# A change to a kernel

A Trainium2 kernel in Tile for eight cores. Each change is traced through the code before it is run; then its result is given, and at the end why.

## The inputs

From the reference program:

~~~python
D_MODEL = 1024
BATCH = 1
SEQ = 2048
DEPTH = 1
GRID_W = 64
CTX_LEN = 256
MLA_HEADS = 8
MLA_NOPE = 64
MLA_ROPE = 32
MLA_V = 64
Q_LORA = 256
KV_LORA = 128
MLA_WIDTH = MLA_HEADS * MLA_V
NA_HEADS = 8
NA_DIM = 64
NA_KR = 8
NA_KC = 16
NA_WIDTH = NA_HEADS * NA_DIM
ROPE_THETA = 10000.0
Q_BLOCK = 128
EPS = 1e-6
KV_SPLITS = (KV_LORA, MLA_ROPE, NA_WIDTH, NA_WIDTH)
Q_SPLITS = (Q_LORA, MLA_WIDTH, NA_WIDTH, NA_WIDTH, D_MODEL, D_MODEL)
KV_COLS = KV_LORA + MLA_ROPE + 2 * NA_WIDTH
IN_WIDTH = KV_COLS + Q_LORA + MLA_WIDTH + 2 * NA_WIDTH + 2 * D_MODEL
kernel_name = "hybrid_mla_natten_gated_dit_layer"
_drawn_inputs = setup_float32
def setup_float32(seed: int = 0) -> dict:
    key = jax.random.key(0)
    ks = jax.random.split(key, 20)
    n = jax.random.normal
    D = D_MODEL
    return {
        "x": n(ks[0], (BATCH, SEQ, D), jnp.float32),
        "c": n(ks[1], (BATCH, D), jnp.float32),
        "ctx": n(ks[2], (BATCH, CTX_LEN, D), jnp.float32),
        "c_ctx": n(ks[3], (D,), jnp.float32),
        "w_mod": n(ks[4], (DEPTH, D, 3 * D), jnp.float32) * (0.5 * D ** -0.5),
        "b_mod": n(ks[5], (DEPTH, 3 * D), jnp.float32) * 0.01,
        "norm_g": 1.0 + 0.05 * n(ks[6], (DEPTH, D), jnp.float32),
        "w_in": n(ks[7], (DEPTH, D, IN_WIDTH), jnp.float32) * D ** -0.5,
        "g_cq": 1.0 + 0.05 * n(ks[8], (DEPTH, Q_LORA), jnp.float32),
        "w_uq": n(ks[9], (DEPTH, Q_LORA, MLA_HEADS * (MLA_NOPE + MLA_ROPE)), jnp.float32) * Q_LORA ** -0.5,
        "g_ckv": 1.0 + 0.05 * n(ks[10], (DEPTH, KV_LORA), jnp.float32),
        "w_ukv": n(ks[11], (DEPTH, KV_LORA, MLA_HEADS * (MLA_NOPE + MLA_V)), jnp.float32) * KV_LORA ** -0.5,
        "rpb": 0.02 * n(ks[12], (DEPTH, NA_HEADS, 2 * NA_KR - 1, 2 * NA_KC - 1), jnp.float32),
        "w_oa": n(ks[13], (DEPTH, MLA_WIDTH, D), jnp.float32) * MLA_WIDTH ** -0.5,
        "w_ob": n(ks[14], (DEPTH, NA_WIDTH, D), jnp.float32) * NA_WIDTH ** -0.5,
        "w_out": n(ks[15], (DEPTH, D, D), jnp.float32) * D ** -0.5,
        "final_g": 1.0 + 0.05 * n(ks[16], (D,), jnp.float32),
    }
def setup_float32(seed=0):
    import zlib
    import numpy as np
    out = dict(_drawn_inputs(seed))
    spreads = {}
    factors = {'ctx': 6.11,
     'c_ctx': 2.781,
     'b_mod': 8.0,
     'norm_g': 8.0,
     'g_cq': 8.0,
     'w_uq': 6.605,
     'g_ckv': 8.0,
     'rpb': 64.0}
    for name, (base, spread) in spreads.items():
        noise = np.random.default_rng([zlib.crc32(name.encode()), seed]).standard_normal(out[name].shape)
        drawn = base * np.exp(spread * noise) if base else spread * noise
        out[name] = __import__('jax').numpy.asarray(drawn.astype(out[name].dtype))
    for name, factor in factors.items():
        out[name] = (out[name] * factor).astype(out[name].dtype)
    return out
def setup_inputs():
    return {k: jnp.asarray(v).astype(jnp.bfloat16) for k, v in setup_float32(0).items()}
~~~

## The kernel

This version passes the check below.

~~~python
import contextlib
import ml_dtypes
import numpy as np
import concourse.bass as bass
import concourse.tile as tile
from concourse import mybir
from concourse.libnrt import PhysicalAddress, get_dma_mask_from_physical, logical_to_physical_core_id
F32, F16, BF = mybir.dt.float32, mybir.dt.float16, mybir.dt.bfloat16
AX = mybir.AxisListType
OP = mybir.AluOpType
AF = mybir.ActivationFunctionType
G8 = [list(range(8))]
ALL = ("core_a", "core_b", "hbm")
NEG = -1.0e30
C_CKV, C_KB, C_VB, C_CQ, C_ZA, C_QB, C_ZB, C_GA, C_GB = 0, 160, 672, 1184, 1440, 1952, 2464, 2976, 4000
def input_shard_spec():
    return {
        "x": (None, ALL, None),
        "ctx": (None, ALL, None),
        "w_mod": (None, None, ALL),
        "b_mod": (None, ALL),
        "rpb": (None, ALL, None, None),
    }
def to_rank0(logical, node):
    src = logical_to_physical_core_id(logical, node, trn_type="TRN2")
    dst = logical_to_physical_core_id(logical - logical % 8, node, trn_type="TRN2")
    return PhysicalAddress.from_phys(dst), get_dma_mask_from_physical(src, dst)
def rope_tables():
    kt = np.zeros((8, 64, 288), np.float32)
    qt = np.zeros((8, 128, 2, 256), np.float32)
    freqs = 10000.0 ** (-np.arange(8, dtype=np.float64) / 8)
    sc = 96.0 ** -0.5
    for r in range(8):
        t = r * 256 + np.arange(256)
        pos = np.stack([t // 64, t % 64])
        for p in range(32):
            h, b, j = p // 16, (p % 16) // 8, p % 8
            ang = (pos[h].astype(np.float32) * np.float32(freqs[j])).astype(np.float64)
            c, s = np.cos(ang), np.sin(ang) * (-1.0 if b == 0 else 1.0)
            kt[r, p, :256], kt[r, 32 + p, :256] = c, s
            kt[r, p, 256:] = 1.0
            for g in range(4):
                qt[r, g * 32 + p, 0], qt[r, g * 32 + p, 1] = c * sc, s * sc
    return kt, qt
def toeplitz_selector():
    e = np.zeros((32, 64, 64), np.float32)
    for kc in range(64):
        for w in range(64):
            o = kc - w + 15
            if 0 <= o < 31:
                e[o, kc, w] = 1.0
    return e
def column_mask():
    w = np.arange(64)
    c0 = np.clip(w - 8, 0, 48)
    kc = np.arange(64)
    ok = (kc[None, :] >= c0[:, None]) & (kc[None, :] < c0[:, None] + 16)
    return np.where(ok, 0.0, NEG).astype(np.float32)
def kernel(tc: tile.TileContext, ins: dict, outs: list) -> None:
    nc = tc.nc
    pid = nc.sync.partition_id()
    rk_np, rq_np = rope_tables()
    ropek_d = nc.inline_tensor(rk_np, name="rope_k")
    ropeq_d = nc.inline_tensor(rq_np, name="rope_q")
    sel_d = nc.inline_tensor(toeplitz_selector().astype(ml_dtypes.bfloat16), name="toep_sel")
    mask_d = nc.inline_tensor(column_mask(), name="col_mask")
    id16_d = nc.inline_tensor(np.eye(128, dtype=np.float16), name="ident16")
    idbf_d = nc.inline_tensor(np.eye(128).astype(ml_dtypes.bfloat16), name="identbf")
    w_in = ins["w_in"][0].rearrange("(k p) c -> p k c", p=128)
    def weave(*streams):
        units = []
        for si, (lst, lo, hi) in enumerate(streams):
            n = len(lst)
            units += [(lo + (hi - lo) * (i + 0.5) / n, si, i, f) for i, f in enumerate(lst)]
        for u in sorted(units, key=lambda u: u[:3]):
            u[3]()
    with contextlib.ExitStack() as es:
        ms = contextlib.ExitStack()
        EN = mybir.EngineType
        ms.enter_context(tc.manual_schedule(engines={EN.PE, EN.Pool, EN.Activation, EN.DVE}))
        cst = es.enter_context(tc.sbuf_pool(name="cst", bufs=1))
        w8 = es.enter_context(tc.sbuf_pool(name="w8", bufs=8))
        act = es.enter_context(tc.sbuf_pool(name="act", bufs=1))
        dr = es.enter_context(tc.tile_pool(name="dr", bufs=1, space=bass.MemoryType.DRAM))
        xtmp = es.enter_context(tc.sbuf_pool(name="xtmp", bufs=1))
        early = contextlib.ExitStack()
        wp = early.enter_context(tc.sbuf_pool(name="wp", bufs=1))
        tmp = wp
        ps_f = es.enter_context(tc.psum_pool(name="ps_f", bufs=5))
        ps_t = es.enter_context(tc.psum_pool(name="ps_t", bufs=2))
        ps_o = es.enter_context(tc.psum_pool(name="ps_o", bufs=1))
        def fill(shape, dt=F32):
            return ps_f.tile(shape, dt, name="f", tag="f")
        def side(shape, dt=F32):
            return ps_t.tile(shape, dt, name="st", tag="t")
        def after(dma, other):
            tc.add_manual_dep(
                dma.ins, other.ins.name,
                mybir.DependencyInfo(mybir.DependencyClass.Sync, mybir.DependencyReason.DATA), reason="DMA turn")
        turn = []
        def queued(d, dep=None):
            if dep is not None:
                after(d, dep)
            if len(turn) >= 3:
                after(d, turn[-3])
            turn.append(d)
        def loadw(name, c0, n, pool=None, dep=None):
            t = wp.tile([128, 8, n], BF, name=name) if pool is None else pool.tile([128, 8, n], BF, name="w8", tag="w8")
            for h in range(0, 8, 4):
                queued(nc.sync.dma_start(out=t[:, h : h + 4, :], in_=w_in[:, h : h + 4, c0 : c0 + n]), dep)
            return t
        sm = cst.tile([16, 128], BF, name="sm")
        sv = cst.tile([11, 128], BF, name="sv")
        sg = cst.tile([3, 128], BF, name="sg")
        idbf = cst.tile([128, 128], BF, name="idbf")
        id16 = cst.tile([128, 128], F16, name="id16")
        xt = act.tile([128, 2, 1024], BF, name="xt")
        ct = wp.tile([32, 1024], BF, name="ct")
        wm = wp.tile([128, 8, 384], BF, name="wm")
        rpbs = cst.tile([15, 31], BF, name="rpbs")
        sel = wp.tile([32, 64, 64], BF, name="sel")
        cmask = cst.tile([64, 64], F32, name="cmask")
        def row(ap):
            return ap.rearrange("(r f) -> r f", f=128)
        wmv = ins["w_mod"][0].rearrange("(k p) c -> p k c", p=128)
        epst = cst.tile([128, 1], F32, name="epst")
        nc.vector.memset(epst[:], 1e-6)
        pre = cst.tile([128, 2], F32, name="pre")
        nc.sync.dma_start(out=xt[:, 0, :], in_=ins["x"][0, 0:128, :])
        nc.scalar.dma_start(out=xt[:, 1, :], in_=ins["x"][0, 128:256, :])
        nc.gpsimd.dma_start(out=sm[0:8, :], in_=row(ins["c"][0]))
        nc.sync.dma_start(out=idbf[:], in_=idbf_d[:, :])
        nc.gpsimd.dma_start(out=sm[8:16, :], in_=row(ins["c_ctx"][:]))
        nc.scalar.dma_start(out=id16[:], in_=id16_d[:, :])
        nc.scalar.activation(pre[:, 1:2], epst[:], AF.Tanh)
        nc.sync.dma_start(out=wm[:, 0:4, :], in_=wmv[:, 0:4, :])
        nc.sync.dma_start(out=ct[:], in_=ins["ctx"][0])
        nc.sync.dma_start(out=wm[:, 4:8, :], in_=wmv[:, 4:8, :])
        nc.gpsimd.dma_start(out=sv[0:8, :], in_=row(ins["norm_g"][0]))
        nc.gpsimd.dma_start(out=sv[8:11, :], in_=row(ins["b_mod"][0]))
        nc.gpsimd.dma_start(out=sg[0:2, :], in_=row(ins["g_cq"][0]))
        nc.gpsimd.dma_start(out=sg[2:3, :], in_=row(ins["g_ckv"][0]))
        Wckv = loadw("Wckv", C_CKV, 160)
        ones_bf = cst.tile([128, 512], BF, name="ones_bf")
        nc.vector.memset(ones_bf[:], 1.0)
        ones16 = cst.tile([128, 128], F16, name="ones16")
        nc.vector.memset(ones16[:], 1.0)
        mhalf = cst.tile([128, 3], F32, name="mhalf")
        nc.vector.memset(mhalf[:], -0.5)
        ssq = cst.tile([128, 3], F32, name="ssq")
        nc.vector.memset(ssq[:], 1.0)
        qT = act.tile([128, 2048], F16, name="qT")
        kT = act.tile([128, 2048], F16, name="kT")
        kTc = act.tile([128, 256], F16, name="kTc")
        V = act.tile([128, 18, 65], BF, name="V")
        nc.vector.memset(V[:, :, 64:65], 2.0)
        rpbT = cst.tile([32, 15], BF, name="rpbT")
        nc.vector.memset(rpbT[:], 0.0)
        for t in (kTc, kT, qT):
            nc.vector.memset(t[96:128, :], 0.0)
        for t in (kTc, kT):
            nc.gpsimd.memset(t[96:97, :], 256.0)
        def warm(n):
            p = fill([128, 512])
            for i in range(n):
                nc.tensor.matmul(p[:], ones_bf[:, 0:128], ones_bf[:], start=True, stop=True)
        warm(7)
        smp = side([128, 16], BF)
        nc.tensor.transpose(smp[:], sm[:], idbf[0:16, 0:16])
        warm(4)
        junk = wp.tile([128, 1024], BF, name="junk")
        junk2 = wp.tile([128, 1024], BF, name="junk2")
        th = cst.tile([128, 16], F32, name="th")
        sil = cst.tile([128, 16], F32, name="sil")
        sch = cst.tile([128, 2, 16], F16, name="sch")
        nc.scalar.activation(junk[:], xt[:, 0, :], AF.Square, accum_out=ssq[:, 0:1])
        nc.scalar.activation(th[:], smp[:], AF.Tanh, scale=0.5)
        nc.vector.tensor_tensor_reduce(
            junk2[:], xt[:, 1, :], xt[:, 1, :], 1.0, 0.0, OP.mult, OP.add, ssq[:, 1:2])
        rstd = cst.tile([128, 3], F32, name="rstd")
        nc.vector.tensor_scalar(rstd[:, 0:2], ssq[:, 0:2], 1.0 / 1024, 1e-6, OP.mult, OP.add)
        nc.gpsimd.tensor_tensor(rstd[:, 0:2], rstd[:, 0:2], mhalf[:, 0:2], op=OP.pow)
        nc.vector.scalar_tensor_tensor(sil[:], th[:], 1.0, smp[:], OP.add, OP.mult)
        nc.vector.tensor_scalar(sch[:, 0, :], sil[:], 0.5, None, op0=OP.mult)
        nc.vector.scalar_tensor_tensor(sch[:, 1, :], sil[:], 0.5, sch[:, 0, :], OP.mult, OP.subtract)
        scv = sch[:].rearrange("p l (s k) -> p l s k", s=2)
        nc.scalar.activation(junk[0:32, :], ct[:], AF.Square, accum_out=ssq[0:32, 2:3])
        smt = cst.tile([128, 14], F32, name="smt")
        dg = cst.tile([128, 3, 128], F16, name="dg")
        mps = side([128, 3, 2, 2])
        for k in range(8):
            for j in range(3):
                nc.tensor.matmul(
                    mps[:, j, :, :], wm[:, k, j * 128 : (j + 1) * 128], scv[:, :, :, k], start=(k == 0 and j == 0),
                    stop=(k == 7), skip_group_check=True)
        svp = fill([128, 11], BF)
        nc.tensor.transpose(svp[:], sv[:], idbf[0:11, 0:11])
        rstc = cst.tile([128, 1], F32, name="rstc")
        nc.vector.tensor_scalar(rstc[:], ssq[:, 2:3], 1.0 / 1024, 1e-6, OP.mult, OP.add)
        for t in range(2):
            nc.vector.tensor_scalar(dg[:, t, :], id16[:], rstd[:, t : t + 1], None, op0=OP.mult)
        nc.vector.tensor_copy(smt[:, 0:11], svp[:])
        modl = cst.tile([128, 3, 2], F32, name="modl")
        nc.vector.tensor_reduce(modl[:], mps[:].rearrange("p j l s -> p j s l"), axis=AX.X, op=OP.add)
        nc.vector.tensor_tensor(
            modl[:], modl[:], smt[:, 8:11].unsqueeze(2).to_broadcast([128, 3, 2]), op=OP.add
        )
        ma = cst.tile([128, 8, 6], F32, name="ma")
        with tc.collective(replica_groups=G8, shared_outs=[ma[:]], sems=1) as cc:
            inc = cc.remote_dma_broadcast_einops(
                ma[:], modl[:].rearrange("p j s -> p (j s)"), remote_sem=cc.sems[0], repeat="R p c -> S p R c"
            )
            mod_sent = cc.last_trigger
            cc.wait_inc(cc.sems[0], inc, acquire=[ma[:]])
        nc.gpsimd.tensor_tensor(rstc[:], rstc[:], mhalf[:, 2:3], op=OP.pow)
        nc.vector.tensor_scalar(dg[:, 2, :], id16[:], rstc[:], None, op0=OP.mult)
        cxp = side([128, 8, 32])
        xps = []
        for k in range(0, 8, 2):
            p = fill([128, 2, 256])
            for j in range(2):
                kc = slice((k + j) * 128, (k + j + 1) * 128)
                for t in range(2):
                    nc.tensor.matmul(
                        p[:, j, t * 128 : (t + 1) * 128], xt[:, t, kc], dg[:, t, :], start=True, stop=True
                    )
                xps.append(p[:, j, :])
        for k in range(8):
            nc.tensor.matmul(cxp[:, k, :], ct[:, k * 128 : (k + 1) * 128], dg[0:32, 2, 0:32], start=True, stop=True)
        sgp = side([128, 3], BF)
        nc.tensor.transpose(sgp[:], sg[:], idbf[0:3, 0:3])
        nc.vector.tensor_copy(smt[:, 11:14], sgp[:])
        warm(4)
        mav = ma[:].rearrange("p r (j s) -> p (r j) s", s=2)
        sa = cst.tile([128, 2, 8], F32, name="sa")
        ss_ = cst.tile([128, 2, 8], F32, name="ss_")
        nc.vector.scalar_tensor_tensor(
            sa[:],
            mav[:, 8:16, :].rearrange("p k s -> p s k"),
            1.0,
            smt[:, 0:8].unsqueeze(1).to_broadcast([128, 2, 8]),
            OP.add,
            OP.mult,
        )
        nc.vector.tensor_copy(ss_[:], mav[:, 0:8, :].rearrange("p k s -> p s k"))
        hT = act.tile([128, 8, 288], F16, name="hT")
        cxs = wp.tile([128, 8, 32], F32, name="cxs")
        def evac(kk, on_dve):
            if on_dve:
                nc.vector.tensor_scalar(
                    hT[:, kk, 0:256], xps[kk], sa[:, 0, kk : kk + 1], ss_[:, 0, kk : kk + 1], OP.mult, OP.add)
            else:
                nc.scalar.activation(
                    hT[:, kk, 0:256], xps[kk], AF.Identity, scale=sa[:, 0, kk : kk + 1], bias=ss_[:, 0, kk : kk + 1])
        nc.vector.tensor_tensor(cxs[:], cxp[:], sa[:, 1, :].unsqueeze(2).to_broadcast([128, 8, 32]), op=OP.mult)
        nc.gpsimd.tensor_tensor(
            hT[:, :, 256:288], cxs[:], ss_[:, 1, :].unsqueeze(2).to_broadcast([128, 8, 32]), op=OP.add)
        for kk in range(8):
            evac(kk, kk % 2 == 1)
        nc.scalar.activation(pre[:, 0:1], epst[:], AF.Ln)
        Wcq = loadw("Wcq", C_CQ, 256, dep=mod_sent)
        rpk = wp.tile([64, 288], F32, name="rpk")
        queued(nc.sync.dma_start(
            out=rpk[:], in_=ropek_d[bass.ds(pid, 1), :, :].rearrange("o p t -> (o p) t")), mod_sent)
        Wkb = loadw("Wkb", C_KB, 512, w8, mod_sent)
        wuqs = wp.tile([128, 2, 8, 96], BF, name="wuqs")
        queued(nc.sync.dma_start(
            out=wuqs[:], in_=ins["w_uq"][0].rearrange("(k p) (h c) -> p k h c", p=128, h=8)), mod_sent)
        wukv = wp.tile([128, 8, 128], BF, name="wukv")
        queued(nc.sync.dma_start(out=wukv[:], in_=ins["w_ukv"][0].rearrange("p (h c) -> p h c", h=8)), mod_sent)
        rpq = wp.tile([128, 2, 256], F32, name="rpq")
        queued(nc.sync.dma_start(
            out=rpq[:], in_=ropeq_d[bass.ds(pid, 1), :, :, :].rearrange("o p a t -> (o p) a t")), mod_sent)
        for t, d in ((rpbs, ins["rpb"][0, 0]), (sel, sel_d[:, :, :]), (cmask, mask_d[:, :])):
            queued(nc.sync.dma_start(out=t[:], in_=d), mod_sent)
        Wqb = loadw("Wqb", C_QB, 512, w8, mod_sent)
        Wvb = loadw("Wvb", C_VB, 512, w8, mod_sent)
        wkr = wp.tile([128, 8, 64], BF, name="wkr")
        nc.gpsimd.tensor_copy(wkr[:, :, 0:32], Wckv[:, :, 128:160])
        for hh in range(2):
            for b in range(2):
                o = hh * 16 + b * 8
                i = hh * 16 + (1 - b) * 8
                nc.gpsimd.tensor_copy(wkr[:, :, 32 + o : 40 + o], Wckv[:, :, 128 + i : 136 + i])
        wuq = wp.tile([128, 2, 1024], BF, name="wuq")
        for k in range(2):
            rv_ = wuq[:, k, 512:768].rearrange("p (h c) -> p h c", h=8)
            nc.gpsimd.tensor_copy(rv_, wuqs[:, k, :, 64:96])
            pv_ = wuq[:, k, 768:1024].rearrange("p (h c) -> p h c", h=8)
            for hh in range(2):
                for b in range(2):
                    o = hh * 16 + b * 8
                    i = hh * 16 + (1 - b) * 8
                    nc.gpsimd.tensor_copy(pv_[:, :, o : o + 8], wuqs[:, k, :, 64 + i : 72 + i])
        for k in range(2):
            nc.gpsimd.tensor_copy(
                wuq[:, k, 0:512].rearrange("p (h c) -> p h c", h=8), wuqs[:, k, :, 0:64])
        def proj(out_ap, W, c0, n, ntok):
            for k in range(8):
                nc.tensor.matmul(out_ap, W[:, k, c0 : c0 + n], hT[:, k, 0:ntok], start=(k == 0), stop=(k == 7))
        kbs = wp.tile([64, 8, 288], F16, name="kbs")
        qbs = wp.tile([64, 8, 256], F16, name="qbs")
        def na_proj(W, dst, n, c):
            p = fill([128, 512])
            proj(p[:, 0:n], W, c * 128, 128, n)
            scl = 0.125 if n == 256 else 1.0
            return lambda: (
                nc.scalar.activation(dst[:, 2 * c, :], p[0:64, 0:n], AF.Copy, scale=scl),
                nc.vector.tensor_scalar(dst[:, 2 * c + 1, :], p[64:128, 0:n], scl, None, op0=OP.mult),
            )
        sq = wp.tile([128, 3, 288], BF, name="sq")
        rk = wp.tile([128, 288], F32, name="rk")
        rq = wp.tile([128, 256], F32, name="rq")
        ckn = wp.tile([128, 288], F16, name="ckn")
        cqn = wp.tile([128, 2, 256], F16, name="cqn")
        ksend = wp.tile([96, 8, 288], F16, name="ksend")
        qsend = wp.tile([96, 8, 256], F16, name="qsend")
        kr1 = wp.tile([32, 288], F32, name="kr1")
        kr2 = wp.tile([32, 288], F32, name="kr2")
        ckp, krp, cqv = fill([128, 512]), fill([128, 512]), fill([128, 2, 256])
        proj(ckp[:, 0:288], Wckv, 0, 128, 288)
        nc.scalar.activation(sq[:, 0, :], ckp[:, 0:288], AF.Square)
        for j in range(2):
            proj(cqv[:, j, :], Wcq, j * 128, 128, 256)
        nc.scalar.activation(sq[:, 1:3, 0:256], cqv[:], AF.Square)
        nrm, nrq = side([128, 512]), side([128, 512])
        nc.tensor.matmul(nrm[:, 0:288], ones_bf[:, 0:128], sq[:, 0, :], start=True, stop=True)
        nc.scalar.activation(rk[:], nrm[:, 0:288], AF.Ln, scale=1.0 / 128, bias=epst[:])
        proj(krp[0:64, 0:288], wkr, 0, 64, 288)
        for j in range(2):
            nc.tensor.matmul(nrq[:, 0:256], ones_bf[:, 0:128], sq[:, 1 + j, 0:256], start=(j == 0), stop=(j == 1))
        nc.scalar.activation(rq[:], nrq[:, 0:256], AF.Ln, scale=1.0 / 256, bias=epst[:])
        nc.scalar.activation(rk[:], rk[:], AF.Exp, scale=-0.5)
        nc.scalar.activation(rq[:], rq[:], AF.Exp, scale=-0.5)
        nc.vector.tensor_tensor(kr1[:], krp[0:32, 0:288], rpk[0:32, :], op=OP.mult)
        nc.vector.tensor_tensor(kr2[:], krp[32:64, 0:288], rpk[32:64, :], op=OP.mult)
        nc.vector.tensor_tensor(kr1[:], kr1[:], kr2[:], op=OP.add)
        nc.vector.tensor_copy(ksend[64:96, :, :], kr1[:].unsqueeze(1).to_broadcast([32, 8, 288]))
        na_proj(Wkb, kbs, 288, 0)()
        e1 = na_proj(Wkb, kbs, 288, 1)
        nc.vector.scalar_tensor_tensor(ckn[:], ckp[:, 0:288], smt[:, 13:14], rk[:], OP.mult, OP.mult)
        for j in range(2):
            nc.vector.scalar_tensor_tensor(
                cqn[:, j, :], cqv[:, j, :], smt[:, 11 + j : 12 + j], rq[:], OP.mult, OP.mult)
        e1()
        e2 = na_proj(Wkb, kbs, 288, 2)
        e2()
        na_proj(Wkb, kbs, 288, 3)()
        rpbT_p = side([31, 15], BF)
        nc.tensor.transpose(rpbT_p[:], rpbs[:], idbf[0:15, 0:15])
        nc.vector.tensor_copy(rpbT[0:31, :], rpbT_p[:])
        SCL = float(96.0 ** -0.5)
        def upq(c0):
            p = fill([128, 2, 256])
            for j in range(2):
                for k in range(2):
                    nc.tensor.matmul(
                        p[:, j, :], wuq[:, k, c0 + j * 128 : c0 + j * 128 + 128], cqn[:, k, :], start=(k == 0), stop=(k == 1))
            return p
        def upk(h):
            p = fill([128, 512])
            for e in range(2):
                nc.tensor.matmul(
                    p[e * 64 : e * 64 + 64, 0:288], wukv[:, h + e, 0:64], ckn[:], start=True, stop=True)
            nc.scalar.copy(ksend[0:64, h, :], p[0:64, 0:288])
            nc.vector.tensor_copy(ksend[0:64, h + 1, :], p[64:128, 0:288])
        q1 = wp.tile([128, 2, 256], F32, name="q1")
        q2 = wp.tile([128, 2, 256], F32, name="q2")
        for h in range(0, 4, 2):
            upk(h)
        for i, (c0, qq) in enumerate(((512, q1), (768, q2))):
            nc.vector.tensor_tensor(
                qq[:], upq(c0)[:], rpq[:, i, :].unsqueeze(1).to_broadcast([128, 2, 256]), op=OP.mult)
        qe = qsend[:].rearrange("p (c e) t -> p c e t", e=2)
        q4 = qsend[:].rearrange("p (c e) t -> p c e t", e=4)
        for c in range(2):
            pn = upq(c * 256)
            for e in range(2):
                nc.scalar.activation(
                    qe[0:64, 2 * c : 2 * c + 2, e, :], pn[e * 64 : e * 64 + 64, :, :], AF.Copy, scale=SCL)
        for e in range(4):
            es_ = slice(e * 32, e * 32 + 32)
            (nc.gpsimd if e == 0 else nc.vector).tensor_tensor(q4[64:96, :, e, :], q1[es_, :, :], q2[es_, :, :], op=OP.add)
        for h in range(4, 8, 2):
            upk(h)
        tb2 = wp.tile([128, 14, 64], BF, name="tb2")
        def toep(hf):
            bp = fill([64, 32, 16])
            for kc in range(32):
                nc.tensor.matmul(bp[:, kc, 0:15], sel[:, hf * 32 + kc, :], rpbT[:], start=True, stop=True)
            cs = slice(hf * 32, hf * 32 + 32)
            def evac_():
                for par in range(2):
                    d0 = 1 - par
                    nc.vector.tensor_tensor(
                        tb2[par * 64 : par * 64 + 64, :, cs], bp[:, :, d0 : d0 + 14].rearrange("p c d -> p d c"),
                        cmask[:, cs].unsqueeze(1).to_broadcast([64, 14, 32]), op=OP.add)
            return evac_
        bt0 = toep(0)
        with tc.collective(replica_groups=G8, shared_outs=[qT[:], kT[:], kTc[:]], sems=1) as cc:
            s = cc.sems[0]
            n = cc.remote_dma_broadcast_einops(
                kT[0:96, :].rearrange("p (r t) -> p r t", r=8), ksend[:, :, 0:256], remote_sem=s,
                rearrange="R p S t -> S p R t")
            n += cc.remote_dma_broadcast_einops(
                kTc[0:96, :].rearrange("p (r t) -> p r t", r=8), ksend[:, :, 256:288], remote_sem=s,
                rearrange="R p S t -> S p R t")
            for qd in range(4):
                n += cc.remote_dma_broadcast_einops(
                    qT[0:96, qd * 512 : (qd + 1) * 512].rearrange("p (r t) -> p r t", r=8),
                    qsend[:, :, qd * 64 : (qd + 1) * 64], remote_sem=s,
                    rearrange="R p S t -> S p R t")
            x1_sent = cc.last_trigger
            cc.wait_inc(s, n, acquire=[qT[:], kT[:], kTc[:]])
        Wza = loadw("Wza", C_ZA, 512, w8, x1_sent)
        Wzb = loadw("Wzb", C_ZB, 512, w8, x1_sent)
        Wgb = [loadw("Wgb", C_GB + j * 512, 512, w8, x1_sent) for j in range(2)]
        Wga = [loadw("Wga", C_GA, 512, w8, x1_sent)]
        vsend = wp.tile([128, 3, 8, 64], BF, name="vsend")
        vbs = wp.tile([128, 3, 8, 64], BF, name="vbs")
        def v_lat(t):
            n = 128 if t < 2 else 32
            vp = fill([128, 512])
            nc.tensor.matmul(vp[0:n, :], ckn[:, t * 128 : t * 128 + n], wukv[:, :, 64:128], start=True, stop=True)
            nc.scalar.copy(vsend[0:n, t, :, :], vp[0:n, :].rearrange("p (h f) -> p h f", h=8))
        def v_nb(t):
            vp = fill([128, 512])
            if t == 2:
                for k in range(8):
                    for j in range(4):
                        nc.tensor.matmul(
                            vp[j * 32 : j * 32 + 32, 0:128], hT[:, k, 256:288], Wvb[:, k, j * 128 : j * 128 + 128],
                            start=(k == 0), stop=(k == 7), tile_position=(0, j * 32))
                for j in range(4):
                    nc.scalar.copy(
                        vbs[0:32, 2, 2 * j : 2 * j + 2, :],
                        vp[j * 32 : j * 32 + 32, 0:128].rearrange("p (h f) -> p h f", h=2))
                return
            for k in range(8):
                nc.tensor.matmul(
                    vp[:], hT[:, k, t * 128 : t * 128 + 128], Wvb[:, k, :], start=(k == 0), stop=(k == 7))
            nc.scalar.copy(vbs[:, t, :, :], vp[:].rearrange("p (h f) -> p h f", h=8))
        for t in range(3):
            v_lat(t)
        na_proj(Wqb, qbs, 256, 0)()
        bt0()
        for c in range(1, 4):
            na_proj(Wqb, qbs, 256, c)()
        toep(1)()
        NV = [640, 512, 512, 512, 512]
        J0 = [2, 6, 4, 2, 0]
        btab = []
        def build_tables():
            for v in range(5):
                nr = NV[v] // 64
                t = cst.tile([128, NV[v] + 256], BF, name=f"btab{v}")
                nc.gpsimd.memset(t[:, NV[v] :], 0.0)
                tv = t[:, 0 : NV[v]].rearrange("p (r c) -> p r c", c=64)
                if v == 0:
                    nc.gpsimd.memset(tv[:, 8:10, :], NEG)
                    nc.gpsimd.tensor_copy(tv[:, 1:8, :], tb2[:, 3:10, :])
                    nc.gpsimd.memset(tv[64:128, 0, :], NEG)
                    nc.gpsimd.tensor_copy(tv[0:64, 0, :], tb2[0:64, 2, :])
                    nc.gpsimd.tensor_copy(tv[64:128, 8, :], tb2[64:128, 10, :])
                else:
                    nc.gpsimd.tensor_copy(tv[:, :, :], tb2[:, J0[v] : J0[v] + nr, :])
                btab.append(t)
        kbT2 = act.tile([128, 2048], F16, name="kbT")
        qbT2 = act.tile([128, 2048], F16, name="qbT")
        kbTc2 = act.tile([128, 256], F16, name="kbTc")
        kbT, qbT, kbTc = kbT2[0:64, :], qbT2[0:64, :], kbTc2[0:64, :]
        Vn = act.tile([128, 18, 64], BF, name="Vn")
        vcd = dr.tile([8, 32, 64], BF, name="vcd")
        vnd = dr.tile([8, 32, 64], BF, name="vnd")
        vv = V[:, 0:16, 0:64].rearrange("p (r a) f -> p r a f", a=2)
        vnv = Vn[:, 0:16, :].rearrange("p (r a) f -> p r a f", a=2)
        mla = {}
        mark = {}
        def s_stream(qd):
            cols = qT[:, qd * 512 : (qd + 1) * 512]
            mx = xtmp.tile([128, 4, 5], F32, name="mxa", bufs=2)
            mla[qd] = [mx, None, None]
            def main(i, o):
                s = fill([128, 512])
                nc.tensor.matmul(
                    s[:], cols[:, i * 128 : (i + 1) * 128], kT[:, o * 512 : o * 512 + 512], start=True, stop=True)
                nc.vector.tensor_reduce(mx[:, i, o : o + 1], s[:], axis=AX.X, op=OP.max)
            def ctxp(i2):
                s = fill([128, 512])
                for j in range(2):
                    i = i2 * 2 + j
                    nc.tensor.matmul(
                        s[:, j * 256 : j * 256 + 256], cols[:, i * 128 : (i + 1) * 128], kTc[:, :], start=True, stop=True)
                nc.vector.tensor_reduce(
                    mx[:, i2 * 2 : i2 * 2 + 2, 4], s[:].rearrange("p (i k) -> p i k", i=2), axis=AX.X, op=OP.max)
            us = [lambda i=i, o=o: main(i, o) for i in range(4) for o in range(4)]
            us += [lambda i2=i2: ctxp(i2) for i2 in range(2)]
            return us
        s0 = s_stream(0)
        weave((s0[:9], 0.0, 1.0), ([lambda t=t: v_nb(t) for t in range(3)], 0.0, 1.0))
        outs2 = [V[:], vcd[:], qbT, kbT, kbTc, Vn[:], vnd[:]]
        with tc.collective(replica_groups=G8, shared_outs=outs2, sems=1) as cc:
            s = cc.sems[0]
            n = cc.remote_dma_broadcast_einops(
                kbT.rearrange("p (r t) -> p r t", r=8), kbs[:, :, 0:256], remote_sem=s,
                rearrange="R p S t -> S p R t")
            n += cc.remote_dma_broadcast_einops(
                kbTc.rearrange("p (r t) -> p r t", r=8), kbs[:, :, 256:288], remote_sem=s,
                rearrange="R p S t -> S p R t")
            n += cc.remote_dma_broadcast_einops(
                qbT.rearrange("p (r t) -> p r t", r=8), qbs[:], remote_sem=s,
                rearrange="R p S t -> S p R t")
            n += cc.remote_dma_broadcast_einops(
                vv, vsend[:, 0:2, :, :], remote_sem=s, rearrange="R p a S f -> S p R a f")
            n += cc.remote_dma_broadcast_einops(
                vcd[:], vsend[0:32, 2, :, :], remote_sem=s, rearrange="R t S f -> S R t f")
            n += cc.remote_dma_broadcast_einops(
                vnv, vbs[:, 0:2, :, :], remote_sem=s, rearrange="R p a S f -> S p R a f")
            n += cc.remote_dma_broadcast_einops(
                vnd[:], vbs[0:32, 2, :, :], remote_sem=s, rearrange="R t S f -> S R t f")
            x2_sent = cc.last_trigger
            build_tables()
            cc.wait_inc(s, n, acquire=outs2)
        nc.gpsimd.dma_start(
            out=V[:, 16:18, 0:64], in_=vcd[:].rearrange("r t f -> (r t) f").rearrange("(a p) f -> p a f", p=128))
        nc.gpsimd.dma_start(
            out=Vn[:, 16:18, :], in_=vnd[:].rearrange("r t f -> (r t) f").rearrange("(a p) f -> p a f", p=128))
        for t in (qbT2, kbT2, kbTc2):
            queued(nc.sync.dma_start(out=t[64:128, :], in_=t[0:64, :]))
        early.close()
        late = es.enter_context(tc.sbuf_pool(name="late", bufs=1, reuse_waits="tile"))
        tmp = es.enter_context(tc.sbuf_pool(name="tmp", bufs=2, reuse_waits="tile"))
        Wga.append(loadw("Wga", C_GA + 512, 512, w8))
        def loadrows(ap):
            t = w8.tile([128, 4, 1024], BF, name="w8", tag="w8")
            for h in range(2):
                queued(nc.sync.dma_start(
                    out=t[:, 2 * h : 2 * h + 2, :], in_=ap[h * 256 : h * 256 + 256, :].rearrange("(k p) c -> p k c", p=128)))
            return t
        wout = [loadrows(ins["w_out"][0, j * 512 : (j + 1) * 512, :]) for j in range(2)]
        wob = loadrows(ins["w_ob"][0])
        woa = loadrows(ins["w_oa"][0])
        fg = cst.tile([128, 512], BF, name="fg")
        for h in range(2):
            queued(nc.sync.dma_start(
                out=fg[h * 64 : h * 64 + 64, :],
                in_=ins["final_g"][h * 512 : h * 512 + 512].unsqueeze(0).to_broadcast([64, 512])))
        half = cst.tile([128, 128], F32, name="half")
        for a in range(2):
            for b in range(2):
                nc.gpsimd.tensor_copy(
                    half[a * 64 : a * 64 + 64, b * 64 : b * 64 + 64], id16[a * 64 : a * 64 + 64, a * 64 : a * 64 + 64])
        szT = late.tile([128, 2, 4, 256], BF, name="szT")
        tg = late.tile([128, 2, 8, 256], F16, name="tg")
        zlate = []
        def gate_z(br, W, c):
            p = fill([128, 2, 256])
            for j in range(2):
                proj(p[:, j, :], W, (c * 2 + j) * 128, 128, 256)
            tz = tmp.tile([128, 512], F32, name="tz", bufs=1)
            pf = p[:].rearrange("p a f -> p (a f)")
            nc.scalar.activation(tz[:], pf, AF.Tanh, scale=0.5)
            zlate.append(lambda: nc.vector.scalar_tensor_tensor(
                szT[:, br, c * 2 : c * 2 + 2, :].rearrange("p a f -> p (a f)"), tz[:], 1.0, pf, OP.add, OP.mult))
        def gate_g(br, W, c):
            p = fill([128, 2, 256])
            for j in range(2):
                proj(p[:, j, :], W[c // 2], ((c % 2) * 2 + j) * 128, 128, 256)
            nc.scalar.activation(
                tg[:, br, c * 2 : c * 2 + 2, :].rearrange("p a f -> p (a f)"),
                p[:].rearrange("p a f -> p (a f)"), AF.Tanh, scale=0.5)
        gbc = cst.tile([128, 1024], F32, name="gbc")
        gd = tmp.tile([128, 8, 128], F16, name="gd", bufs=1)
        gh = cst.tile([128, 8], F32, name="gh")
        nc.gpsimd.tensor_scalar(gh[:], mav[:, 16:24, 0], 0.5, None, op0=OP.mult)
        nc.gpsimd.tensor_tensor(
            gd[:], id16[:].unsqueeze(1).to_broadcast([128, 8, 128]),
            gh[:].unsqueeze(2).to_broadcast([128, 8, 128]), op=OP.mult)
        def gate_bc(hf):
            gp = fill([128, 512])
            for j in range(4):
                nc.tensor.matmul(gp[:, j * 128 : (j + 1) * 128], ones16[:], gd[:, hf * 4 + j, :], start=True, stop=True)
            nc.scalar.copy(gbc[:, hf * 512 : hf * 512 + 512], gp[:])
        def gate_fold(i):
            hs = slice((i % 2) * 512, (i % 2) * 512 + 512)
            w = wout[i // 8][:, (i // 2) % 4, hs]
            nc.gpsimd.tensor_tensor(w, w, gbc[:, hs], op=OP.mult)
        osA = act.tile([64, 4, 8, 64], BF, name="osA")
        orA = act.tile([64, 4, 8, 64], BF, name="orA")
        osB = act.tile([128, 2, 8, 64], BF, name="osB")
        orB = act.tile([128, 2, 8, 64], BF, name="orB")
        yB = late.tile([128, 8, 256], BF, name="yB")
        na = {}
        def na_geom(i):
            R, c = i % 8, i // 8
            p_ = 2 * R + c
            var = {0: 1, 1: 2, 14: 3, 15: 4}.get(p_, 0)
            t0 = {0: 0, 1: 0, 14: 12, 15: 12}.get(p_, p_ - 2)
            return R, c, p_, var, t0, NV[var]
        def na_s(i, part):
            if part == 0:
                for e in range(2):
                    na[i + e] = [fill([128, 512]), None]
            else:
                for e in range(2):
                    na[i + e][1] = fill([128, 512])
            for e in range(2):
                R, c, p_, var, t0, nw = na_geom(i + e)
                hp = slice(e * 64, e * 64 + 64)
                q, k, kc = qbT2[hp, p_ * 128 : (p_ + 1) * 128], kbT2[hp, :], kbTc2[hp, :]
                sA, sB = na[i + e][:2]
                if part == 0:
                    nc.tensor.matmul(sA[:], q, k[:, t0 * 128 : t0 * 128 + 512], start=True, stop=True)
                    continue
                if nw > 512:
                    nc.tensor.matmul(sB[:, 0:128], q, k[:, t0 * 128 + 512 : t0 * 128 + 640], start=True, stop=True)
                nc.tensor.matmul(sB[:, nw - 512 : nw - 256], q, kc, start=True, stop=True)
            for e in range(2):
                R, c, p_, var, t0, nw = na_geom(i + e)
                n = nw + 256
                if part == 0:
                    lg = tmp.tile([128, 896], F32, name="lg", bufs=3)
                    mx = tmp.tile([128, 2], F32, name="mx", bufs=3)
                    nc.vector.tensor_tensor_reduce(
                        lg[:, 0:512], na[i + e][0][:], btab[var][:, 0:512], 1.0, -3.0e38, OP.add, OP.max, mx[:, 0:1])
                    na[i + e] += [lg, mx]
                    continue
                sA, sB, lg, mx = na[i + e]
                nc.vector.tensor_tensor_reduce(
                    lg[:, 512:n], sB[:, 0 : n - 512], btab[var][:, 512:n], 1.0, mx[:, 0:1], OP.add, OP.max, mx[:, 1:2])
                nm = tmp.tile([128, 1], F32, name="nm", bufs=3)
                nc.vector.tensor_scalar(nm[:], mx[:, 1:2], -1.0, None, op0=OP.mult)
                na[i + e] = [lg, nm]
        def na_e(i):
            n = na_geom(i)[5] + 256
            lg, nm = na[i]
            pr = tmp.tile([128, 896], BF, name="pr", bufs=3)
            rs = tmp.tile([128, 1], F32, name="rs", bufs=5)
            nc.scalar.activation(pr[:, 0:n], lg[:, 0:n], AF.Exp, bias=nm[:], accum_out=rs[:])
            na[i] = [pr, rs]
        def na_t(i):
            R, c, p_, var, t0, nw = na_geom(i)
            pr, rs = na[i]
            nt = nw // 128
            tp = fill([128, 7, 128], BF)
            for j in range(nt + 2):
                nc.tensor.transpose(tp[:, j, :], pr[:, j * 128 : (j + 1) * 128], idbf[:])
            pt = tmp.tile([128, 7, 128], BF, name="pt")
            nc.scalar.copy(pt[:, 0 : nt + 2, :], tp[:, 0 : nt + 2, :])
            na[i] = [pt, rs]
        def na_v(i):
            R, c, p_, var, t0, nw = na_geom(i)
            pt, rs = na.pop(i)
            nt = nw // 128
            on = fill([128, 64])
            for j in range(nt + 2):
                vt = t0 + j if j < nt else 16 + j - nt
                nc.tensor.matmul(on[:], pt[:, j, :], Vn[:, vt, :], start=(j == 0), stop=(j == nt + 1))
            ri = tmp.tile([128, 1], F32, name="ri")
            nc.vector.reciprocal(ri[:], rs[:])
            nc.vector.tensor_scalar(osB[:, c, R, :], on[:], ri[:], 0.5, OP.mult, OP.mult)
        def na_stream(lo, hi):
            us = []
            def unit(f, i):
                if lo <= i < hi:
                    us.append(lambda: f(i))
            for i in range(lo, hi + 4, 2):
                unit(lambda i: na_s(i, 0), i)
                unit(na_v, i - 4)
                unit(na_t, i - 2)
                unit(lambda i: na_s(i, 1), i)
                unit(na_v, i - 3)
                unit(na_t, i - 1)
                unit(na_e, i)
                unit(na_e, i + 1)
            return us
        def fin(qd):
            mx = mla[qd][0]
            m1 = tmp.tile([128, 4], F32, name="m1")
            nc.vector.tensor_reduce(m1[:], mx[:], axis=AX.X, op=OP.max)
            m16 = tmp.tile([128, 4], F16, name="m16")
            nc.vector.tensor_scalar(m16[:], m1[:], -1.0 / 256, None, op0=OP.mult)
            mt = fill([128, 512])
            for i in range(4):
                nc.tensor.matmul(
                    mt[:, i * 128 : (i + 1) * 128], m16[:, i : i + 1].to_broadcast([128, 128]), id16[:],
                    start=True, stop=True)
            nc.vector.tensor_copy(qT[96:97, qd * 512 : (qd + 1) * 512], mt[96:97, :])
        def t_stream(qd):
            cols = qT[:, qd * 512 : (qd + 1) * 512]
            st_ = {}
            def score(kt):
                st = side([128, 512])
                lk = kT[:, kt * 128 : (kt + 1) * 128] if kt < 16 else kTc[:, (kt - 16) * 128 : (kt - 15) * 128]
                nc.tensor.matmul(st[:], lk, cols, start=True, stop=True)
                pt = tmp.tile([128, 512], BF, name="pta", bufs=4)
                nc.scalar.activation(pt[:], st[:], AF.Exp)
                st_[kt] = pt
            def value(kt):
                if kt == 0:
                    mla[qd][1] = ps_o.tile([128, 4, 65], F32, name="oacc", tag="o")
                o_ = mla[qd][1]
                pt = st_.pop(kt)
                for i in range(4):
                    nc.tensor.matmul(
                        o_[:, i, :], pt[:, i * 128 : (i + 1) * 128], V[:, kt, :],
                        start=(kt == 0 and i == 0), stop=(kt == 17), skip_group_check=True)
                if kt == 17:
                    ri = tmp.tile([128, 4], F32, name="ria")
                    nc.vector.reciprocal(ri[:], o_[:, :, 64])
                    ov = osA[:, qd, :, :].rearrange("t (i e) f -> t i e f", e=2)
                    for e in range(2):
                        mark["os"] = nc.vector.tensor_tensor(
                            ov[:, :, e, :], o_[e * 64 : e * 64 + 64, :, 0:64],
                            ri[e * 64 : e * 64 + 64, :].unsqueeze(2).to_broadcast([64, 4, 64]), op=OP.mult)
            def step(k):
                if k < 18:
                    score(k)
                if k >= 2:
                    value(k - 2)
            return [lambda k=k: step(k) for k in range(20)]
        def send_back(src, dst, c, i):
            n = tail.remote_dma_broadcast_einops(
                dst[:, c, :, :], src[:, c, :, :], remote_sem=tail.sems[i], rearrange="R p S f -> S p R f")
            tail.wait_inc(tail.sems[i], n, acquire=[dst[:, c, :, :]])
        def exchange_back(src, dst, c):
            with tc.collective(replica_groups=G8, shared_outs=[dst[:, c, :, :]], sems=1) as cc:
                n = cc.remote_dma_broadcast_einops(
                    dst[:, c, :, :], src[:, c, :, :], remote_sem=cc.sems[0], rearrange="R p S f -> S p R f")
                cc.wait_inc(cc.sems[0], n, acquire=[dst[:, c, :, :]])
        def b_stream(c):
            oz = tmp.tile([128, 4, 128], BF, name="ozb", bufs=2)
            cs = slice(c * 128, (c + 1) * 128)
            def tr():
                tp = fill([128, 4, 128], BF)
                sv = orB[:, c, :, :].rearrange("p h f -> p (h f)")
                for j in range(4):
                    nc.tensor.transpose(tp[:, j, :], sv[:, j * 128 : (j + 1) * 128], idbf[:])
                nc.vector.tensor_tensor(oz[:], tp[:], szT[:, 1, :, cs], op=OP.mult)
            def mm(j4):
                p = fill([128, 4, 128])
                for j in range(4):
                    jj = j4 * 4 + j
                    for k in range(4):
                        nc.tensor.matmul(
                            p[:, j, :], wob[:, k, jj * 128 : (jj + 1) * 128], oz[:, k, :], start=(k == 0), stop=(k == 3))
                nc.vector.scalar_tensor_tensor(
                    yB[:, j4 * 4 : j4 * 4 + 4, cs], tg[:, 1, j4 * 4 : j4 * 4 + 4, cs], 1.0, p[:], OP.add, OP.mult)
            return [tr] + [lambda j=j: mm(j) for j in range(2)]
        def o_stream(qd):
            ts = slice(qd * 64, qd * 64 + 64)
            d = {}
            def u0():
                tp = fill([128, 4, 64], BF)
                sv = orA[:, qd, :, :].rearrange("p h f -> p (h f)")
                for j in range(4):
                    nc.tensor.transpose(tp[:, j, :], sv[:, j * 128 : (j + 1) * 128], idbf[0:64, 0:64])
                d["oz"] = tmp.tile([128, 4, 64], BF, name="oz")
                nc.vector.tensor_tensor(d["oz"][:], tp[:], szT[:, 0, :, ts], op=OP.mult)
                d["yT"] = tmp.tile([128, 8, 64], BF, name="yT")
            def u1(hf):
                oz, yT = d["oz"], d["yT"]
                p = fill([128, 4, 64])
                for j in range(4):
                    for k in range(4):
                        nc.tensor.matmul(
                            p[:, j, :], woa[:, k, (hf * 4 + j) * 128 : (hf * 4 + j + 1) * 128], oz[:, k, :],
                            start=(k == 0), stop=(k == 3))
                t = tmp.tile([128, 4, 64], F32, name="yt")
                nc.vector.scalar_tensor_tensor(
                    t[:], tg[:, 0, hf * 4 : hf * 4 + 4, ts], 1.0, p[:], OP.add, OP.mult)
                nc.vector.tensor_tensor(yT[:, hf * 4 : hf * 4 + 4, :], t[:], yB[:, hf * 4 : hf * 4 + 4, ts], op=OP.add)
            def u2(part):
                yT = d["yT"]
                if part == 0:
                    d["p"] = fill([128, 512])
                p = d["p"]
                b = (qd % 2) * 64
                for k in range(5) if part == 0 else range(5, 9):
                    for hf in range(2):
                        if k == 0:
                            w, v = idbf[:, b : b + 64], xt[:, qd // 2, hf * 512 : hf * 512 + 512]
                        else:
                            w, v = yT[:, k - 1, :], wout[(k - 1) // 4][:, (k - 1) % 4, hf * 512 : hf * 512 + 512]
                        nc.tensor.matmul(p[hf * 64 : hf * 64 + 64, :], w, v, start=(k == 0), stop=(k == 8))
                if part == 1:
                    jk = tmp.tile([128, 512], BF, name="jk", bufs=1)
                    d["so"] = tmp.tile([128, 1], F32, name="so")
                    nc.scalar.activation(jk[:], p[:], AF.Square, accum_out=d["so"][:])
            def u3():
                sp = fill([128, 1])
                nc.tensor.matmul(sp[:], half[:], d["so"][:], start=True, stop=True)
                rv = tmp.tile([128, 1], F32, name="rv")
                nc.vector.tensor_scalar(rv[:], sp[:], 1.0 / 1024, 1e-6, OP.mult, OP.add)
                d["rr"] = tmp.tile([128, 1], F32, name="rr")
                nc.gpsimd.tensor_tensor(d["rr"][:], rv[:], mhalf[:, 0:1], op=OP.pow)
                d["pf"] = tmp.tile([128, 512], F32, name="pf", bufs=1)
                nc.vector.tensor_tensor(d["pf"][:], d["p"][:], fg[:], op=OP.mult)
            def u4():
                res = tmp.tile([128, 512], BF, name="res")
                mark["res"] = nc.vector.tensor_scalar(res[:], d["pf"][:], d["rr"][:], None, op0=OP.mult)
                for arm in tc.SwitchCoreId([EN.Pool], n=256):
                    pa, mask = to_rank0(arm.logical, arm.node_id_4)
                    rank = arm.logical % 8
                    tail.remote_dma(
                        gs[qd][:, rank, :], res[:], remote_sem=tail.sems[2 + qd], pid=pa.pnc, routing_id=pa.rid,
                        dma_engine_mask=mask)
                    if rank == 0:
                        n = sum(bin(to_rank0(arm.logical + k, arm.node_id_4)[1]).count("1") for k in range(8))
                        tail.wait_inc(tail.sems[2 + qd], n, acquire=[gs[qd][:]])
            def u5(late=None):
                g = gs[qd]
                ov = outs[0][0].rearrange("(r q t) d -> t q r d", q=4, t=64)
                for hf in range(2):
                    d_ = nc.sync.dma_start(
                        out=ov[:, qd, :, hf * 512 : hf * 512 + 512], in_=g[hf * 64 : hf * 64 + 64, :, :])
                    if late is not None:
                        after(d_, mark[late])
            return [u0, lambda: u1(0), lambda: u1(1), lambda: u2(0), lambda: u2(1), u3, u4, u5]
        gz = [lambda b=b, W=W, c=c: gate_z(b, W, c) for b, W in ((0, Wza), (1, Wzb)) for c in range(2)]
        gb = [lambda hf=hf: gate_bc(hf) for hf in range(2)]
        gg = [lambda b=b, W=W, c=c: gate_g(b, W, c) for b, W in ((1, Wgb), (0, Wga)) for c in range(4)]
        gf = [lambda k=k: gate_fold(k) for k in range(16)]
        def zpop():
            while zlate:
                zlate.pop(0)()
        weave((s0[9:], 0.0, 0.65), (gz[:3], 0.0, 1.0), ([zpop] * 2, 0.3, 0.95))
        fin(0)
        zpop()
        gz[3]()
        zpop()
        ms.close()
        ms.enter_context(tc.manual_schedule(engines={EN.PE, EN.Pool}))
        weave(
            (t_stream(0), 0.0, 1.0), (s_stream(1), 0.0, 0.8), (na_stream(0, 6), 0.0, 1.0), (gg[:2] + gb, 0.1, 0.8),
            ([lambda: fin(1)], 0.9, 0.92))
        exchange_back(osA, orA, 0)
        weave(
            (t_stream(1), 0.0, 1.0), (s_stream(2), 0.0, 0.8), (na_stream(6, 12), 0.0, 0.95), (gg[2:4], 0.1, 1.0),
            (gf, 0.0, 1.0), ([lambda: fin(2)], 0.9, 0.92))
        exchange_back(osB, orB, 0)
        exchange_back(osA, orA, 1)
        gs = [w8.tile([128, 8, 512], BF, name="w8", tag="w8") for _ in range(4)]
        for g in gs:
            nc.gpsimd.memset(g[:], 0.0)
        weave(
            (t_stream(2), 0.0, 1.0), (s_stream(3), 0.0, 0.8), (na_stream(12, 16), 0.0, 0.7),
            (gg[4:] + b_stream(0), 0.0, 1.0), ([lambda: exchange_back(osB, orB, 1)], 0.8, 0.9), ([lambda: fin(3)], 0.9, 0.92))
        ms.close()
        es.enter_context(tc.manual_schedule(engines={EN.PE, EN.Pool, EN.Activation, EN.DVE}))
        o0, o1, o2, o3 = (o_stream(i) for i in range(4))
        tail = es.enter_context(tc.collective(
            replica_groups=G8, shared_outs=[orA[:, 2, :, :], orA[:, 3, :, :]] + [g[:] for g in gs], sems=6))
        send_back(osA, orA, 2, 0)
        bs = b_stream(1)
        o0[0]()
        bs[0]()
        o0[1]()
        mid = o0[2:5] + bs[1:2] + o0[5:7] + bs[2:] + o1[:1] + [o0[7]] + o1[1:5] + o2[:1] + o1[5:7] + o2[1:3]
        weave((t_stream(3), 0.0, 1.0), (mid, 0.0, 0.85))
        send_back(osA, orA, 3, 1)
        for u in o2[3:5] + [lambda: o1[7]("os")] + o3[:1] + o2[5:6] + o3[1:2] + o2[6:7] + o3[2:7]:
            u()
        o2[7]("res")
        o3[7]()
~~~

## The check

Each version is built for the chip and then run in the instruction-level simulator with its race detector on. The run must end, and the outputs must be finite and agree with the reference within bounds. A version can fail by a data race, a semaphore race, a deadlock, NaN or inf, wrong values, a read of memory that it has not written, or a refusal by the build. The simulator fills memory that was never written with NaN and refuses most reads of bytes that still belong to an earlier tile. Tile gives a tile its slot at its first write; tiles of one tag take their slots in the order in which the code first writes them, while other ready work may be reordered; a deadlock over slots is found when the kernel is built. The race detector takes semaphore waits and drains, with what follows from them, as order. Queue order serves between TensorE's matmuls and transposes, except in the row-tile case below; on another engine it does not order a compute instruction's write after an earlier compute instruction's read, whatever the distance. It also counts as data races, when nothing orders them, two engines on one PSUM bank and 32-partition quadrant, reads included; two matmuls from different row tiles of one tiling mode into one bank and quadrant; and two Pool instructions in which different Q7 cores both read or both write the same 16 partitions, the cores being counted from each operand's start partition. A wait on an engine's compute instruction covers its earlier compute instructions. Most reads of SBUF or PSUM bytes last written under another tensor's name are refused, padding included.

## Change 1, to the kernel above

~~~diff
--- before.py
+++ after.py
@@ -827,25 +827,25 @@
         weave((s0[9:], 0.0, 0.65), (gz[:3], 0.0, 1.0), ([zpop] * 2, 0.3, 0.95))
         fin(0)
         zpop()
-        gz[3]()
-        zpop()
         ms.close()
         ms.enter_context(tc.manual_schedule(engines={EN.PE, EN.Pool}))
+        gs = []
+        def make_gs():
+            for _ in range(4):
+                gs.append(w8.tile([128, 8, 512], BF, name="w8", tag="w8"))
+                nc.gpsimd.memset(gs[-1][:], 0.0)
+        def at(t, f):
+            return ([f], t, t)
+        nas = na_stream(0, 16)
         weave(
-            (t_stream(0), 0.0, 1.0), (s_stream(1), 0.0, 0.8), (na_stream(0, 6), 0.0, 1.0), (gg[:2] + gb, 0.1, 0.8),
-            ([lambda: fin(1)], 0.9, 0.92))
-        exchange_back(osA, orA, 0)
-        weave(
-            (t_stream(1), 0.0, 1.0), (s_stream(2), 0.0, 0.8), (na_stream(6, 12), 0.0, 0.95), (gg[2:4], 0.1, 1.0),
-            (gf, 0.0, 1.0), ([lambda: fin(2)], 0.9, 0.92))
-        exchange_back(osB, orB, 0)
-        exchange_back(osA, orA, 1)
-        gs = [w8.tile([128, 8, 512], BF, name="w8", tag="w8") for _ in range(4)]
-        for g in gs:
-            nc.gpsimd.memset(g[:], 0.0)
-        weave(
-            (t_stream(2), 0.0, 1.0), (s_stream(3), 0.0, 0.8), (na_stream(12, 16), 0.0, 0.7),
-            (gg[4:] + b_stream(0), 0.0, 1.0), ([lambda: exchange_back(osB, orB, 1)], 0.8, 0.9), ([lambda: fin(3)], 0.9, 0.92))
+            at(-0.02, gz[3]), at(-0.01, zpop),
+            (t_stream(0), 0.0, 1.06), (t_stream(1), 1.0, 2.06), (t_stream(2), 2.0, 3.0),
+            (s_stream(1), -0.06, 0.84), (s_stream(2), 0.94, 1.84), (s_stream(3), 1.9, 2.78),
+            at(0.92, lambda: fin(1)), at(1.92, lambda: fin(2)), at(2.88, lambda: fin(3)),
+            (nas, -0.03, 2.55), (gb, 0.2, 0.4), (gg, 0.15, 2.6), (gf, 0.9, 1.9),
+            at(1.09, lambda: exchange_back(osA, orA, 0)), at(1.63, lambda: exchange_back(osB, orB, 0)),
+            at(2.09, lambda: exchange_back(osA, orA, 1)), at(2.58, lambda: exchange_back(osB, orB, 1)),
+            at(2.65, make_gs), (b_stream(0), 2.75, 3.0))
         ms.close()
         es.enter_context(tc.manual_schedule(engines={EN.PE, EN.Pool, EN.Activation, EN.DVE}))
         o0, o1, o2, o3 = (o_stream(i) for i in range(4))
~~~

### Trace

1. The diff, in order.
 - `gz[3]()` and `zpop()` move from before `ms.close()` into the weave at -0.02 and -0.01: one `f` bank, `tz` (bufs=1), `szT`.
 - `gs` becomes an empty list filled by `make_gs` at 2.65: four `w8` slots, Pool memsets.
 - `at(t, f)` is a one-unit stream with lo = hi = t.
 - `nas = na_stream(0, 16)` replaces three separate streams: tags `lg`, `mx`, `nm`, `pr`, `rs`, `pt`, `ri`, `f`.
 - Three weaves become one: `t_stream` 0 to 2 (`t`, `pta`, `oacc`), `s_stream` 1 to 3 (`f`, `mxa`), `fin`, `gb`, `gg`, `gf`, four `exchange_back` calls, `b_stream(0)`.

2. Building the weave. For `at`, n = 1 and the position is `lo + 0 * 0.5 = t`. Sort keys are `(pos, si, i)`, so functions are never compared. `gb`, `gg`, `gf` are lists and `zpop` is callable. `s_stream(1..3)`, `b_stream(0)` and the `t_stream`s now run their outer code together at construction, calling `tile()` for three `mxa` and one `ozb`. Does that seize slots early? A slot is taken at the first write, so no.

3. `mxa`, bufs=2. `s_stream(1)` has 18 units over -0.06..0.84, first at -0.035, last at 0.815. `fin(1)` is at 0.92. `s_stream(2)` runs 0.965 to 1.815, with `fin(2)` at 1.92. `s_stream(3)` runs 1.924 to 2.756, with `fin(3)` at 2.88. Tile 1 shares with tile 0, already read by `fin(0)`. Tile 2 needs tile 0 gone. Tile 3 needs tile 1 gone, and `fin(1)` reads it at 0.92. All 20 columns of each are written before its `fin`. Closed.

4. Row 96 of `qT`. `s_stream(q)` must see zero there and `t_stream(q)` must see the shift. `t_stream(1)` steps lie at 1.0 + 0.053(k+0.5), first 1.0265, after `fin(1)` at 0.92. `t_stream(2)` starts at 2.025, after `fin(2)` at 1.92. Each `fin(q)` follows the last unit of `s_stream(q)`. `fin(3)` precedes `t_stream(3)`, which comes after the weave. Each `fin` writes only its own 512 columns. The values are unchanged.

5. Overlapping `t_stream`s and `oacc`, bufs=1. `t_stream(0)` step 19, holding `value(17)` and the DVE reads of `oacc`, is at 0.053 × 19.5 = 1.0335. `t_stream(1)` step 0 at 1.0265 comes just before it. Can PE stall on `oacc` before the step that frees it? `value(0)` of stream 1 is in its step 2, at 1.1325, after 1.0335. Likewise stream 1 ends at 2.0335 and stream 2's `value(0)` is at 2.125. The start flag fires only there, so it cannot clear the bits of the earlier group in mid-accumulation. Closed.

6. `pta`, bufs=4, and `side`, two banks. At 1.0265 the live probabilities are kt=17 of stream 0 and kt=0 of stream 1; kt=16 was consumed at 0.9805. `st_` is a separate dictionary per stream, so kt=0 does not overwrite a key. Each `st` bank is freed by its own Exp. At most three `pta` are held in a step. Closed.

7. The NA stream. Units: group 0 has 4, group 2 has 6, groups 4 to 14 have 8 each, group 16 has 4, group 18 has 2: 64 in all. Positions are -0.03 + 2.58(j+0.5)/64.
 Group 4 in order: `na_s(4,0)`, `na_v(0)`, `na_t(2)`, `na_s(4,1)`, `na_v(1)`, `na_t(3)`, `na_e(4)`, `na_e(5)`.
 - `lg`: two live until the group's `na_e`; three slots.
 - `pr`: 2 and 3 are read by `na_t` before `na_e(4)` writes; three slots.
 - `pt`: 0 and 1 are held, and `na_v(0)` precedes the write of `pt(2)`; two slots suffice.
 - `rs`: after `na_e(5)`, items 2 to 5 are live; five slots.
 Groups 6, 8, 12 and 14, which formerly met stream boundaries, follow the same pattern. The last group holds `na_v(14)` and `na_v(15)`. Closed.

8. The `f` banks, five. Does any `f` tile survive across units in a way that stops in-order PE? `na_s` part 0 holds two, read by the DVE instructions of that same unit; part 1 unpacks `sA` but reads only `sB`. `s`, `mt`, `tp`, `on`, `gp` and the projections are also evacuated within their unit. The exception is `gate_z`: its `pf` is read by `zpop`. That bank lives from -0.02 to -0.01, and the first NA unit is at -0.0098, after the pop. `s_stream(1)` unit 0 at -0.035 precedes both. PE never needs a bank whose release waits on a later PE instruction.

9. `tz`, bufs=1. Before the weave, `zpop()` after `fin(0)` consumes `gz[2]`. `gz[3]` then writes `tz` and `zpop` reads it. Activation and DVE are no longer under manual order there, but the RAW dependencies through `tz`, `pf` and `szT` are Tile's. `szT` is next read by `b_stream(0)` at 2.79.

10. `w8`, eight slots. First writes: Wkb, Wqb, Wvb, Wza, Wzb, two Wgb, Wga0, then Wga1, two wout, wob, woa. The last five need the first five released; the latest release is Wzb, read by `gz[3]` at -0.02, which waits on none of those loads. `gs` then needs the Wgb and Wga slots. `gg` has eight units at 0.15 + 0.30625(k+0.5): first 0.303, last 2.447. `make_gs` at 2.65 follows all of them. The total is wout ×2 + wob + woa + four `gs` = 8. `gs` is filled before `tail` lists `g[:]` and before `u4` writes; the closures see the same list. Each tile is memset under its own name.

11. Gate folding. `gb` is at 0.25 and 0.35, and `gf` runs 0.931 to 1.869, each unit reading `gbc` already written by both halves. Its Pool operands are all in SBUF. Each `w` slice starts at partition 0 and covers 128, as do the `gs` memsets, so each Q7 core meets only its own partitions.

12. The exchanges.
 - `exchange_back(osA, orA, 0)` at 1.09: `osA[:,0]` is written at 1.0335.
 - `exchange_back(osB, orB, 0)` at 1.63: it needs `na_v(0..7)`. `na_v(7)` is unit 34 + 4 = 38, at -0.03 + 2.58 × 38.5/64 = 1.522. Later items have c=1 and write `osB[:,1]`.
 - `osA` 1 at 2.09, after 2.0335.
 - `osB` 1 at 2.58: `na_v(15)` is unit 63, at 2.53.
 All are traced after their producers. The sequence A0, B0, A1, B1 is the same on every core, and the `with` blocks do not nest. Each waits for the increments counted on its own `cc.sems[0]`.

13. Can a Pool wait in an exchange close a cycle? Pool work queued behind it is `gf`, `make_gs` and later exchanges. `osA` and `osB` need PE, Activation and DVE, and none of their units before an exchange reads a result of that later Pool work. `b_stream(0)` at 2.79, 2.875 and 2.958 reads `orB[:,0]`, acquired at 1.63, and `tg[:,1]` from `gg[0..3]`, the last at 1.222. No cycle.

14. The tail. `send_back(osA, orA, 2, 0)` follows stream 2, which ends at 2.975. `b_stream(1)` uses `orB[:,1]` from 2.58. `mark["os"]` is read after `t_stream(3)` resets it. `ms.close()` still precedes the four-engine schedule. No tile size or bufs value grows, so no space sum is needed.

15. Weighing. The riskiest accesses are the single `oacc` bank under overlapping streams, closed by `value(k - 2)`, which puts the first write at 1.1325, and `osB[:,0]` sent at 1.63, closed by `na_v(7)` at 1.522. No fault was found; the remaining doubt is automatic scheduling on Activation and DVE over one longer section. The forecast is a pass.

Verdict before the run: it passes the check (chance of passing: 86 in 100).

### Result

The version passed the check.

## Why change 1 passed

A near version read memory that it had not written, or went out of bounds:

~~~text
concourse.bass_interp.WorkerFailure: Worker process crashed during simulation: 1 (exit code 1), 2 (exit code 1), 5 (exit code 1), 6 (exit code 1), 7 (exit code 1), 8 (exit code 1)
Worker 1 raised RuntimeError: Attempt to read data for sbuf tensor osB_823 (id: 99) accessed memory that's uninitialized
(The other workers' errors are in this exception's `raised`, and on stderr.)
~~~

From that version to this one:

~~~diff
--- before.py
+++ after.py
@@ -844,5 +844,5 @@
             at(0.92, lambda: fin(1)), at(1.92, lambda: fin(2)), at(2.88, lambda: fin(3)),
             (nas, -0.03, 2.55), (gb, 0.2, 0.4), (gg, 0.15, 2.6), (gf, 0.9, 1.9),
-            at(1.09, lambda: exchange_back(osA, orA, 0)), at(1.5, lambda: exchange_back(osB, orB, 0)),
+            at(1.09, lambda: exchange_back(osA, orA, 0)), at(1.63, lambda: exchange_back(osB, orB, 0)),
             at(2.09, lambda: exchange_back(osA, orA, 1)), at(2.58, lambda: exchange_back(osB, orB, 1)),
             at(2.65, make_gs), (b_stream(0), 2.75, 3.0))
~~~

The easiest place to break is the send of `osB[:, 0]`, whose position in the merged weave is only a number. `exchange_back(osB, orB, 0)` reads `src[:, c, :, :]` with all eight R. Those are written one at a time by `nc.vector.tensor_scalar(osB[:, c, R, :], ...)` in `na_v(0)` to `na_v(7)`.

`na_stream(0, 16)` has 64 units over -0.03 to 2.55. `na_v(6)` is unit 35, at about 1.401, and `na_v(7)` is unit 38, at about 1.522. `at(1.63, ...)` therefore calls the send after all eight writes, and Tile's dependency tracking then orders the send after them.

The near version differs only in `at(1.5, ...)`. Its send was traced with R = 7 still unwritten, so no earlier write existed for it to wait on. The message, "tensor osB_823 ... uninitialized", agrees; the missing row, R = 7, follows from the code's positions and is not printed in the message. The rule, from the code and Tile's tracing, is that a read is ordered only after writes issued before it.

The other sends also follow their producers: `osA` at 1.09 after 1.0335 and at 2.09 after 2.0335, and `osB` at 2.58 after `na_v(15)` at about 2.530. The single `oacc` bank holds as well, because `value(k - 2)` puts the next stream's first write at 1.1325.

On a chip. No chip run of this version is shown, and a pass in the simulator leaves that open.

The trace in hindsight. The forecast was right. Step 12 decided it by placing `na_v(7)` at 1.522, ahead of the send at 1.63; the recount agrees, and the near version's failure at 1.5 confirms that margin.

Step 12's "Each waits for the increments" misstates the mechanism: `cc.wait_inc` here only declares the count and holds no engine. This core's later accesses to the `acquire=` buffer, such as `b_stream(0)` reading `orB[:, 0]`, wait for it. The conclusion that no cycle forms stands.

The pass settles, for the simulator, step 15's doubt about automatic scheduling on Activation and DVE over the longer section.

To carry over. When separate weaves are merged and an exchange is placed by a position number, compute the position of the last unit that writes the sent buffer and check that the exchange comes after it.
